# Differential-attention scores and combine reworked: one PSUM tile per 64-row sub-head, probabilities transposed before the value products

A Trainium2 kernel in Tile, reviewed for correctness before it was run.

## The reference

~~~python
import math
import jax, jax.numpy as jnp
from jax import lax
import numpy as np
D_MODEL = 2048
BATCH = 1
SEQ = 256
DEPTH = 1
MOBA_HEADS = 8
MOBA_HEAD_DIM = 128
MOBA_WIDTH = MOBA_HEADS * MOBA_HEAD_DIM
MOBA_BLOCK = 256
MOBA_TOPK = 3
MOBA_Q_CHUNK = 32
DIFF_HEADS = 8
DIFF_QK_DIM = 64
DIFF_V_DIM = 2 * DIFF_QK_DIM
DIFF_QK_WIDTH = DIFF_HEADS * 2 * DIFF_QK_DIM
DIFF_WIDTH = DIFF_HEADS * DIFF_V_DIM
DIFF_Q_BLOCK = 128
ROPE_THETA = 10000.0
FFN_HIDDEN = ((8 * D_MODEL + 3 * 256 - 1) // (3 * 256)) * 256
LN_EPS = 1e-5
RMS_EPS = 1e-5
DEEPNORM_ALPHA = (2.0 * DEPTH) ** 0.25
DEEPNORM_BETA = (8.0 * DEPTH) ** -0.25
IN_SIZES = (MOBA_WIDTH, MOBA_WIDTH, MOBA_WIDTH,
            DIFF_QK_WIDTH, DIFF_QK_WIDTH, DIFF_WIDTH,
            D_MODEL, D_MODEL)
IN_COLS = sum(IN_SIZES)
IN_SPLITS = tuple(int(s) for s in np.cumsum(IN_SIZES)[:-1])
kernel_name = 'moba_diffattn_gated_deepnorm_block'
def _rope(t, pos):
    d = t.shape[-1]
    half = d // 2
    inv_freq = ROPE_THETA ** (-jnp.arange(half, dtype=jnp.float32) * 2.0 / d)
    ang = pos.astype(jnp.float32)[:, None] * inv_freq[None, :]
    shape = (pos.shape[0],) + (1,) * (t.ndim - 3) + (half,)
    cos = jnp.cos(ang).reshape(shape)
    sin = jnp.sin(ang).reshape(shape)
    tf = t.astype(jnp.float32)
    t1, t2 = tf[..., :half], tf[..., half:]
    return jnp.concatenate([t1 * cos - t2 * sin, t2 * cos + t1 * sin], axis=-1).astype(t.dtype)
def _layer_norm(t, g, b):
    tf = t.astype(jnp.float32)
    mu = jnp.mean(tf, axis=-1, keepdims=True)
    var = jnp.mean(jnp.square(tf - mu), axis=-1, keepdims=True)
    return ((tf - mu) * lax.rsqrt(var + LN_EPS) * g.astype(jnp.float32) + b.astype(jnp.float32)).astype(t.dtype)
def _moba_attention(q, k, v):
    B, S, H, Dh = q.shape
    nb = -(-S // MOBA_BLOCK)
    s_pad = nb * MOBA_BLOCK
    pad = ((0, 0), (0, s_pad - S), (0, 0), (0, 0))
    qh = jnp.pad(q, pad).astype(jnp.float32).transpose(0, 2, 1, 3)
    kb = jnp.pad(k, pad).astype(jnp.float32).transpose(0, 2, 1, 3).reshape(B, H, nb, MOBA_BLOCK, Dh)
    vb = jnp.pad(v, pad).astype(jnp.float32).transpose(0, 2, 1, 3).reshape(B, H, nb, MOBA_BLOCK, Dh)
    k_mean = jnp.mean(kb, axis=3)
    gate = jnp.einsum('bhsd,bhnd->bhsn', qh, k_mean)
    q_blk = jnp.arange(s_pad) // MOBA_BLOCK
    past = jnp.arange(nb)[None, :] < q_blk[:, None]
    gate = jnp.where(past[None, None], gate, -jnp.inf)
    topk = min(MOBA_TOPK, nb)
    _, sel = lax.top_k(gate, topk)
    sel_valid = jnp.arange(topk)[None, :] < q_blk[:, None]
    C = MOBA_Q_CHUNK
    n_chunk = s_pad // C
    q_c = qh.reshape(B, H, n_chunk, C, Dh).transpose(2, 0, 1, 3, 4)
    sel_c = sel.reshape(B, H, n_chunk, C, topk).transpose(2, 0, 1, 3, 4)
    valid_c = sel_valid.reshape(n_chunk, C, topk)
    scale = Dh ** -0.5
    bi = jnp.arange(B)[:, None, None, None]
    hi = jnp.arange(H)[None, :, None, None]
    key_off = jnp.arange(MOBA_BLOCK)
    def chunk_fn(args):
        c, qc, selc, validc = args
        kg = kb[bi, hi, selc]
        vg = vb[bi, hi, selc]
        s_sel = jnp.einsum('bhcd,bhcjkd->bhcjk', qc, kg) * scale
        s_sel = jnp.where(validc[None, None, :, :, None], s_sel, -jnp.inf).reshape(B, H, C, topk * MOBA_BLOCK)
        blk = (c * C) // MOBA_BLOCK
        k_own = lax.dynamic_index_in_dim(kb, blk, axis=2, keepdims=False)
        v_own = lax.dynamic_index_in_dim(vb, blk, axis=2, keepdims=False)
        s_own = jnp.einsum('bhcd,bhkd->bhck', qc, k_own) * scale
        q_off = (c * C) % MOBA_BLOCK + jnp.arange(C)
        s_own = jnp.where(key_off[None, :] <= q_off[:, None], s_own, -jnp.inf)
        p = jax.nn.softmax(jnp.concatenate([s_sel, s_own], axis=-1), axis=-1)
        p_sel = p[..., :topk * MOBA_BLOCK].reshape(B, H, C, topk, MOBA_BLOCK)
        p_own = p[..., topk * MOBA_BLOCK:]
        return (jnp.einsum('bhcjk,bhcjkd->bhcd', p_sel, vg)
                + jnp.einsum('bhck,bhkd->bhcd', p_own, v_own))
    out = lax.map(chunk_fn, (jnp.arange(n_chunk), q_c, sel_c, valid_c))
    out = out.transpose(1, 0, 3, 2, 4).reshape(B, s_pad, H * Dh)
    return out[:, :S]
def _diff_attention(q, k, v, lam, subln_w, lam_init):
    B, S, H, _, dq = q.shape
    dv = v.shape[-1]
    qh = q.astype(jnp.float32).transpose(0, 2, 3, 1, 4)
    kh = k.astype(jnp.float32).transpose(0, 2, 3, 1, 4)
    vh = v.astype(jnp.float32).transpose(0, 2, 1, 3)
    nq = S // DIFF_Q_BLOCK
    q_blocks = qh.reshape(B, H, 2, nq, DIFF_Q_BLOCK, dq).transpose(3, 0, 1, 2, 4, 5)
    kpos = jnp.arange(S)
    scale = dq ** -0.5
    def block_fn(args):
        i, qb = args
        s = jnp.einsum('bhmqd,bhmkd->bhmqk', qb, kh) * scale
        qpos = i * DIFF_Q_BLOCK + jnp.arange(DIFF_Q_BLOCK)
        s = jnp.where(kpos[None, :] <= qpos[:, None], s, -jnp.inf)
        p = jax.nn.softmax(s, axis=-1)
        a = p[:, :, 0] - lam * p[:, :, 1]
        return jnp.einsum('bhqk,bhkd->bhqd', a, vh)
    o = lax.map(block_fn, (jnp.arange(nq), q_blocks))
    o = o.transpose(1, 0, 3, 2, 4).reshape(B, S, H, dv)
    o = o * lax.rsqrt(jnp.mean(jnp.square(o), axis=-1, keepdims=True) + RMS_EPS)
    o = o * subln_w.astype(jnp.float32) * (1.0 - lam_init)
    return o.reshape(B, S, H * dv)
def _mixer(h, w_in, lambda_qk, subln_w, w_branch_a, w_branch_b, w_out, lam_init):
    B, S, _ = h.shape
    pos = jnp.arange(S)
    z = h @ w_in
    qa, ka, va, qb, kb, vb, ga, gb = jnp.split(z, IN_SPLITS, axis=-1)
    qa = _rope(qa.reshape(B, S, MOBA_HEADS, MOBA_HEAD_DIM), pos)
    ka = _rope(ka.reshape(B, S, MOBA_HEADS, MOBA_HEAD_DIM), pos)
    va = va.reshape(B, S, MOBA_HEADS, MOBA_HEAD_DIM)
    y_a = _moba_attention(qa, ka, va).astype(h.dtype)
    lq = lambda_qk.astype(jnp.float32)
    lam = jnp.exp(jnp.sum(lq[0] * lq[1])) - jnp.exp(jnp.sum(lq[2] * lq[3])) + lam_init
    qb = _rope(qb.reshape(B, S, DIFF_HEADS, 2, DIFF_QK_DIM), pos)
    kb = _rope(kb.reshape(B, S, DIFF_HEADS, 2, DIFF_QK_DIM), pos)
    vb = vb.reshape(B, S, DIFF_HEADS, DIFF_V_DIM)
    y_b = _diff_attention(qb, kb, vb, lam, subln_w, lam_init).astype(h.dtype)
    m = jax.nn.sigmoid(ga) * (y_a @ w_branch_a) + jax.nn.sigmoid(gb) * (y_b @ w_branch_b)
    return m @ w_out
def _swiglu(h, w_ffn_in, w_ffn_out):
    g, u = jnp.split(h @ w_ffn_in, 2, axis=-1)
    return (jax.nn.silu(g) * u) @ w_ffn_out
def setup_inputs(seed: int = 0) -> dict:
    key = jax.random.key(seed)
    ks = jax.random.split(key, 14)
    f32 = jnp.float32
    col_scale = np.ones((IN_COLS,), np.float32)
    starts = (0,) + IN_SPLITS
    for idx in (2, 5):
        col_scale[starts[idx]:starts[idx] + IN_SIZES[idx]] = DEEPNORM_BETA
    x = jax.random.normal(ks[0], (BATCH, SEQ, D_MODEL), f32)
    w_in = jax.random.normal(ks[1], (DEPTH, D_MODEL, IN_COLS), f32) * (D_MODEL ** -0.5) * jnp.asarray(col_scale)
    lambda_qk = 0.1 * jax.random.normal(ks[2], (DEPTH, 4, DIFF_QK_DIM), f32)
    diff_subln_w = 1.0 + 0.02 * jax.random.normal(ks[3], (DEPTH, DIFF_V_DIM), f32)
    w_branch_a = jax.random.normal(ks[4], (DEPTH, MOBA_WIDTH, D_MODEL), f32) * (MOBA_WIDTH ** -0.5) * DEEPNORM_BETA
    w_branch_b = jax.random.normal(ks[5], (DEPTH, DIFF_WIDTH, D_MODEL), f32) * (DIFF_WIDTH ** -0.5) * DEEPNORM_BETA
    w_out = jax.random.normal(ks[6], (DEPTH, D_MODEL, D_MODEL), f32) * (D_MODEL ** -0.5) * DEEPNORM_BETA
    ln1_g = 1.0 + 0.02 * jax.random.normal(ks[7], (DEPTH, D_MODEL), f32)
    ln1_b = 0.02 * jax.random.normal(ks[8], (DEPTH, D_MODEL), f32)
    w_ffn_in = jax.random.normal(ks[9], (DEPTH, D_MODEL, 2 * FFN_HIDDEN), f32) * (D_MODEL ** -0.5) * DEEPNORM_BETA
    w_ffn_out = jax.random.normal(ks[10], (DEPTH, FFN_HIDDEN, D_MODEL), f32) * (FFN_HIDDEN ** -0.5) * DEEPNORM_BETA
    ln2_g = 1.0 + 0.02 * jax.random.normal(ks[11], (DEPTH, D_MODEL), f32)
    ln2_b = 0.02 * jax.random.normal(ks[12], (DEPTH, D_MODEL), f32)
    return {'x': x, 'w_in': w_in, 'lambda_qk': lambda_qk, 'diff_subln_w': diff_subln_w,
            'w_branch_a': w_branch_a, 'w_branch_b': w_branch_b, 'w_out': w_out,
            'ln1_g': ln1_g, 'ln1_b': ln1_b, 'w_ffn_in': w_ffn_in, 'w_ffn_out': w_ffn_out,
            'ln2_g': ln2_g, 'ln2_b': ln2_b}
def reference(x, w_in, lambda_qk, diff_subln_w, w_branch_a, w_branch_b, w_out,
              ln1_g, ln1_b, w_ffn_in, w_ffn_out, ln2_g, ln2_b):
    h = x
    for l in range(DEPTH):
        lam_init = 0.8 - 0.6 * math.exp(-0.3 * l)
        mix = _mixer(h, w_in[l], lambda_qk[l], diff_subln_w[l], w_branch_a[l], w_branch_b[l], w_out[l], lam_init)
        h = _layer_norm(DEEPNORM_ALPHA * h + mix, ln1_g[l], ln1_b[l])
        h = _layer_norm(DEEPNORM_ALPHA * h + _swiglu(h, w_ffn_in[l], w_ffn_out[l]), ln2_g[l], ln2_b[l])
    return h
_drawn_inputs = setup_inputs
def setup_inputs(seed=0):
    import zlib
    import numpy as np
    out = dict(_drawn_inputs(seed))
    spreads = {}
    factors = {'lambda_qk': 4.948,
     'diff_subln_w': 30.608,
     'w_branch_a': 9.238,
     'ln1_g': 7.632,
     'ln1_b': 7.705,
     'ln2_g': 24.874,
     'ln2_b': 24.727}
    for name, (base, spread) in spreads.items():
        noise = np.random.default_rng([zlib.crc32(name.encode()), seed]).standard_normal(out[name].shape)
        drawn = base * np.exp(spread * noise) if base else spread * noise
        out[name] = __import__('jax').numpy.asarray(drawn.astype(out[name].dtype))
    for name, factor in factors.items():
        out[name] = (out[name] * factor).astype(out[name].dtype)
    return out
~~~

## The kernel before

This version failed with a data race:

~~~text
PsumBankConflict: PSUM bank conflict (core 0): PE WRITE(sc_b0m0_0_1706) and the earlier PE WRITE(sc_b0m0_0_1706) both use PSUM bank 4, partitions 0-31, and nothing orders them: the earlier instruction is PE instruction #969 and engine PE is only synchronized with PE instructions through #876. PSUM collision: two Tensor Engine matmuls from different row tiles (stationary operands at SBUF partitions 0 and 64, tiling mode 64x128) write the same PSUM bank quadrant (partitions 0-127 and 0-127) without ordering. The PE array runs different row tiles of one tiling mode concurrently; on trn2 this is NRT error 1004 (PSUM_COLLISION) at 4 or more fp32 columns per matmul and silently wrong sums at 1-2 columns. Order the two with a semaphore wait, or put them on different banks. (neuron-cc's scheduler fences such pairs, in a pass concourse does not run; Tile serializes the accesses to each PSUM bank.)
Prior Instruction I-1707 :  PE Matmult wait:S[Activation_49]>=128 out=[dt.float32@sc_b0m0_0_1706_set:[[512, 128], [1, 128]]] in=[dt.float32@qkB0_1241_set+1024:[[2048, 64], [1, 128]], dt.float32@qkB0_1241_set:[[2048, 64], [1, 128]]] start_tensor_calc=True stop_tensor_calc=True tile_size=(64, 128) tile_position=(0, 0) 
[cut]
~~~

~~~python
import math
from contextlib import ExitStack
import numpy as np
import concourse.bass as bass
import concourse.tile as tile
from concourse import mybir
from concourse.masks import make_identity, make_causal_mask
from concourse._compat import with_exitstack
F32 = mybir.dt.float32
F32R = mybir.dt.float32r
AF = mybir.ActivationFunctionType
ALU = mybir.AluOpType
AX = mybir.AxisListType
P = 128
S = 256
NM = S // P
D = 2048
KD = D // P
HEADS = 8
HD = 128
WIDTH = HEADS * HD
HALF_A = 64
HALF_B = 32
FFN = 5632
KF = FFN // P
N = 512
NB_Z = 20
NB_D = D // N
NB_F = FFN // N
LN_EPS = 1e-5
RMS_EPS = 1e-5
ALPHA = 2.0 ** 0.25
LAM_INIT = 0.8 - 0.6 * math.exp(-0.3 * 0)
SCALE_A = 128.0 ** -0.5
SCALE_B = 64.0 ** -0.5
MASK = -1e30
@with_exitstack
def decoder_block(ctx, tc, xT, x, wz, lam_qk, subln, wa, wb, wo, g1, b1, wf, wfo, g2, b2,
                  cs_a, cs_b, out):
    nc = tc.nc
    const = ctx.enter_context(tc.tile_pool(name="const", bufs=1))
    wp = ctx.enter_context(tc.tile_pool(name="wp", bufs=8))
    big = ctx.enter_context(tc.tile_pool(name="big", bufs=12))
    sp = ctx.enter_context(tc.tile_pool(name="sp", bufs=8))
    sm = ctx.enter_context(tc.tile_pool(name="sm", bufs=8))
    ps = ctx.enter_context(tc.tile_pool(name="ps", bufs=4, space=bass.MemoryType.PSUM))
    def bigt(shape, dt, name):
        return big.tile([P] + shape, dt, tag="big", name=name)
    def scr(name):
        return sp.tile([P, N], F32, tag="s", name=name)
    def small(name, n=4):
        return sm.tile([P, n], F32, tag="sm%d" % n, name=name)
    def acc(name):
        return ps.tile([P, N], F32, tag="acc", name=name)
    def tmp(name):
        return ps.tile([P, N], F32, tag="tmp", name=name)
    def split(src, hi, lo):
        nc.scalar.copy(hi, src)
        nc.vector.tensor_sub(lo, src, hi)
    def weights(src, name, first=False):
        raw = wp.tile([P, 2 * 1024], F32, tag="raw", name="raw_" + name, bufs=3)
        if first:
            for i in range(2):
                nc.sync.dma_start(raw[:, i * 1024:(i + 1) * 1024], src[:, i * 1024:(i + 1) * 1024])
        else:
            nc.sync.dma_start(raw, src)
        res = []
        for i in range(2):
            wh = wp.tile([P, 2, N], F32R, tag="wh", name="wh%d_%s" % (i, name))
            wl = wp.tile([P, 2, N], F32R, tag="wl", name="wl%d_%s" % (i, name))
            part = raw[:, i * 1024:(i + 1) * 1024].rearrange("p (a n) -> p a n", n=N)
            split(part, wh, wl)
            res.append((wh, wl))
        return res
    def mm3(ac, xh, xl, wh, wl, start, stop):
        nc.tensor.matmul(ac, xh, wh, start=start, stop=False)
        nc.tensor.matmul(ac, xh, wl, start=False, stop=False)
        nc.tensor.matmul(ac, xl, wh, start=False, stop=stop)
    def product(src, kts, stat, name, m_split=False, first=False, mid=None):
        accs = [acc("acc_%s_%d" % (name, m)) for m in range(NM)]
        done = []
        for c in range(kts // 4):
            pairs = weights(src[:, c * 2048:(c + 1) * 2048], "%s_%d" % (name, c), first and c == 0)
            for i, (wh, wl) in enumerate(pairs):
                for a in range(2):
                    kt = c * 4 + i * 2 + a
                    done.append((kt, wh[:, a, :], wl[:, a, :]))
                    if not m_split:
                        for m in range(NM):
                            xh, xl = stat(m, kt)
                            mm3(accs[m], xh, xl, wh[:, a, :], wl[:, a, :], kt == 0, kt == kts - 1)
                    else:
                        xh, xl = stat(0, kt)
                        mm3(accs[0], xh, xl, wh[:, a, :], wl[:, a, :], kt == 0, kt == kts - 1)
        if m_split:
            if mid is not None:
                mid(accs[0])
            for kt, wh, wl in done:
                xh, xl = stat(1, kt)
                mm3(accs[1], xh, xl, wh, wl, kt == 0, kt == kts - 1)
        return accs
    xh = [None] * NM
    xl = [None] * NM
    xth = bigt([KD // 2, S], F32R, "xth0"), bigt([KD // 2, S], F32R, "xth1")
    xtl = bigt([KD // 2, S], F32R, "xtl0"), bigt([KD // 2, S], F32R, "xtl1")
    for q in range(8):
        xs = scr("xs%d" % q)
        nc.scalar.dma_start(xs, xT[:, q * N:(q + 1) * N])
        v = xs.rearrange("p (a t) -> p a t", t=S)
        h, o = q // 4, (q % 4) * 2
        split(v, xth[h][:, o:o + 2, :], xtl[h][:, o:o + 2, :])
    def stat_x(m, kt):
        h, o = kt // 8, kt % 8
        return xth[h][:, o, m * P:(m + 1) * P], xtl[h][:, o, m * P:(m + 1) * P]
    csa = const.tile([P, NM, 3, HALF_A], F32, name="csa")
    csb = const.tile([P, NM, 3, HALF_B], F32, name="csb")
    lq = const.tile([P, 4, 64], F32, name="lq")
    w8 = const.tile([P, HD], F32, name="w8")
    def bcast(ap, n):
        return bass.AP(tensor=ap.tensor, offset=ap.offset, ap=[[0, P], [1, n]])
    ident = const.tile([P, P], F32, name="ident")
    cmask = const.tile([P, P], F32, name="cmask")
    mhalf = const.tile([P, 4], F32, name="mhalf")
    lam = const.tile([P, 4], F32, name="lam")
    def constants():
        nc.scalar.dma_start(csa, cs_a)
        nc.scalar.dma_start(csb, cs_b)
        nc.scalar.dma_start(lq.rearrange("p a b -> p (a b)"), bcast(lam_qk, 256))
        nc.scalar.dma_start(w8, bcast(subln, HD))
        make_identity(nc, ident)
        make_causal_mask(nc, cmask, MASK)
        nc.gpsimd.memset(mhalf, -0.5)
        nc.gpsimd.tensor_scalar(w8, w8, 1.0 - LAM_INIT, None, op0=ALU.mult)
        pr = scr("lam_pr")
        nc.vector.tensor_mul(pr[:, 0:64], lq[:, 0, :], lq[:, 1, :])
        nc.vector.tensor_mul(pr[:, 64:128], lq[:, 2, :], lq[:, 3, :])
        nc.vector.tensor_reduce(lam[:, 0:2], pr[:, 0:128].rearrange("p (a b) -> p a b", b=64), axis=AX.X, op=ALU.add)
        nc.scalar.activation(lam[:, 2:4], lam[:, 0:2], AF.Exp)
        nc.vector.tensor_sub(lam[:, 0:1], lam[:, 3:4], lam[:, 2:3])
        nc.vector.tensor_scalar(lam[:, 0:1], lam[:, 0:1], -LAM_INIT, None, op0=ALU.add)
    def rsqrt_of(dst, src, scale, eps):
        nc.gpsimd.tensor_scalar(dst, src, scale, eps, op0=ALU.mult, op1=ALU.add)
        n = dst.shape[-1]
        nc.gpsimd.tensor_tensor(dst, dst, mhalf[:, 0:n], op=ALU.pow)
    def rope(ac, m, cs, half, name):
        nh = N // (2 * half)
        z = ac.rearrange("p (h t d) -> p h t d", t=2, d=half)
        a = scr("ra_" + name)
        b = scr("rb_" + name)
        av = a.rearrange("p (h t d) -> p (h t) d", t=2, d=half)
        zv = ac.rearrange("p (h t d) -> p (h t) d", t=2, d=half)
        bv = b.rearrange("p (h t d) -> p h t d", t=2, d=half)
        def tab(i, n):
            return cs[:, m, i:i + 1, :].to_broadcast([P, n, half])
        nc.vector.tensor_tensor(av, zv, tab(0, 2 * nh), op=ALU.mult)
        nc.vector.tensor_tensor(bv[:, :, 0, :], z[:, :, 1, :], tab(2, nh), op=ALU.mult)
        nc.vector.tensor_tensor(bv[:, :, 1, :], z[:, :, 0, :], tab(1, nh), op=ALU.mult)
        nc.gpsimd.tensor_add(a, a, b)
        return a
    def transposed(src, name):
        t = tmp("tp_" + name)
        for h in range(4):
            nc.tensor.transpose(t[:, h * P:(h + 1) * P], src[:, h * P:(h + 1) * P], ident)
        return t
    def qk_block(blk, cs, half, qk, w, name):
        accs = product(wz[blk], KD, stat_x, name, first=(blk == 0))
        if blk == 0:
            constants()
        for m in range(NM):
            r = rope(accs[m], m, cs, half, "%s_%d" % (name, m))
            t = transposed(r, "%s_%d" % (name, m))
            nc.scalar.copy(qk[:, w, :, m * P:(m + 1) * P], t.rearrange("p (h q) -> p h q", q=P))
    def v_block(blk, v, g, name):
        accs = product(wz[blk], KD, stat_x, name)
        for m in range(NM):
            nc.scalar.copy(v[:, m, g * N:(g + 1) * N], accs[m])
    mask_b = cmask.rearrange("p (o k) -> p o k", o=1)
    def softmax(sc, nh, kw, scale, name):
        s = scr("s_" + name)
        scv = sc[:, :nh * kw].rearrange("p (h k) -> p h k", k=kw)
        sv = s[:, :nh * kw].rearrange("p (h k) -> p h k", k=kw)
        if kw > P:
            nc.scalar.copy(sv[:, :, :kw - P], scv[:, :, :kw - P])
        nc.vector.tensor_tensor(sv[:, :, kw - P:], scv[:, :, kw - P:],
                                mask_b.to_broadcast([P, nh, P]), op=ALU.add)
        mx = small("mx_" + name)
        nc.vector.tensor_reduce(mx[:, :nh], sv, axis=AX.X, op=ALU.max)
        nc.vector.tensor_scalar(mx[:, :nh], mx[:, :nh], -scale, None, op0=ALU.mult)
        sums = small("sum_" + name)
        for h in range(nh):
            nc.scalar.activation(sv[:, h, :], sv[:, h, :], AF.Exp, bias=mx[:, h:h + 1], scale=scale,
                                 accum_out=sums[:, h:h + 1])
        nc.vector.reciprocal(sums[:, :nh], sums[:, :nh])
        return sv, sums
    def scale_rows(sv, r, nh, kw):
        nc.gpsimd.tensor_tensor(sv, sv, r[:, :nh].rearrange("p (h o) -> p h o", o=1).to_broadcast([P, nh, kw]),
                                op=ALU.mult)
    def scores(qk, sub, m, heads, name):
        kw = (m + 1) * P
        t = tmp("sc_" + name)
        for i, (h, r0, rn) in enumerate(heads):
            nc.tensor.matmul(t[:, i * kw:(i + 1) * kw], qk[r0:r0 + rn, 0, h, m * P:(m + 1) * P],
                             qk[r0:r0 + rn, 1, h, 0:kw], start=True, stop=True)
        return t
    def p_transposed(p0, p1, name):
        t = tmp("pt_" + name)
        nc.tensor.transpose(t[:, 0:P], p0, ident)
        nc.tensor.transpose(t[:, P:2 * P], p1[:, 0:P], ident)
        nc.tensor.transpose(t[:, 2 * P:3 * P], p1[:, P:2 * P], ident)
        pt = scr("pT_" + name)
        nc.scalar.copy(pt[:, :3 * P], t[:, :3 * P])
        return pt
    def attn_a(g, qk, v, yh, yl):
        nm = "a%d" % g
        s0, r0 = softmax(scores(qk, 1, 0, [(h, 0, P) for h in range(4)], nm + "m0"), 4, P, SCALE_A, nm + "m0")
        scale_rows(s0, r0, 4, P)
        for hp in range(2):
            n1 = "%sm1_%d" % (nm, hp)
            s1, r1 = softmax(scores(qk, 1, 1, [(2 * hp + i, 0, P) for i in range(2)], n1), 2, S, SCALE_A, n1)
            scale_rows(s1, r1, 2, S)
            y = tmp("y_" + n1)
            for i in range(2):
                h = 2 * hp + i
                pt = p_transposed(s0[:, h, :], s1[:, i, :], "%s_%d" % (n1, i))
                hc = slice((g * 4 + h) * HD, (g * 4 + h + 1) * HD)
                nc.tensor.matmul(y[:, i * S:(i + 1) * S], v[:, 0, hc], pt[:, 0:S], start=True, stop=False)
                nc.tensor.matmul(y[:, i * S + P:(i + 1) * S], v[:, 1, hc], pt[:, S:S + P], start=False, stop=True)
            hs = slice(g * 4 + 2 * hp, g * 4 + 2 * hp + 2)
            split(y.rearrange("p (h q) -> p h q", q=S), yh[:, hs, :], yl[:, hs, :])
    def combine(sv, r, nh, kw):
        c = small("cb")
        rv = r[:, :2 * nh].rearrange("p (h t) -> p h t", t=2)
        nc.vector.tensor_scalar(c[:, :nh].rearrange("p (h o) -> p h o", o=1), rv[:, :, 1:2], lam[:, 0:1], None,
                                op0=ALU.mult)
        ev = sv.rearrange("p (h t) k -> p h t k", t=2)
        for h in range(nh):
            nc.vector.tensor_scalar(ev[:, h, 0, :], ev[:, h, 0, :], rv[:, h, 0:1], None, op0=ALU.mult)
            nc.vector.scalar_tensor_tensor(ev[:, h, 0, :], ev[:, h, 1, :], c[:, h:h + 1], ev[:, h, 0, :],
                                           op0=ALU.mult, op1=ALU.add)
        return ev
    def attn_b(g, qk, v, yh, yl):
        nm = "b%d" % g
        o = [None, None]
        for m in range(NM):
            o[m] = None
        a0 = []
        for hp in range(2):
            n0 = "%sm0_%d" % (nm, hp)
            hl = [(2 * hp + i, 64 * t, 64) for i in range(2) for t in range(2)]
            s0, r0 = softmax(scores(qk, 2, 0, hl, n0), 4, P, SCALE_B, n0)
            a0.append(combine(s0, r0, 2, P))
        o = [tmp("o_%s_%d" % (nm, m)) for m in range(NM)]
        for h in range(4):
            n1 = "%sm1_%d" % (nm, h)
            hl = [(h, 64 * t, 64) for t in range(2)]
            s1, r1 = softmax(scores(qk, 2, 1, hl, n1), 2, S, SCALE_B, n1)
            a1 = combine(s1, r1, 1, S)
            pt = p_transposed(a0[h // 2][:, h % 2, 0, :], a1[:, 0, 0, :], n1)
            hc = slice((g * 4 + h) * HD, (g * 4 + h + 1) * HD)
            oc = slice(h * HD, (h + 1) * HD)
            nc.tensor.matmul(o[0][:, oc], pt[:, 0:P], v[:, 0, hc], start=True, stop=True)
            nc.tensor.matmul(o[1][:, oc], pt[:, P:2 * P], v[:, 0, hc], start=True, stop=False)
            nc.tensor.matmul(o[1][:, oc], pt[:, 2 * P:3 * P], v[:, 1, hc], start=False, stop=True)
        for m in range(NM):
            ss = small("ss_%s_%d" % (nm, m))
            on = scr("on_%s_%d" % (nm, m))
            for h in range(4):
                oc = slice(h * HD, (h + 1) * HD)
                nc.scalar.activation(on[:, oc], o[m][:, oc], AF.Square, accum_out=ss[:, h:h + 1])
            rsqrt_of(ss[:, :4], ss[:, :4], 1.0 / HD, RMS_EPS)
            for h in range(4):
                oc = slice(h * HD, (h + 1) * HD)
                nc.vector.scalar_tensor_tensor(on[:, oc], o[m][:, oc], ss[:, h:h + 1], w8, op0=ALU.mult,
                                               op1=ALU.mult)
            t = transposed(on, "on_%s_%d" % (nm, m))
            tv = t.rearrange("p (h q) -> p h q", q=P)
            split(tv, yh[:, g * 4:(g + 1) * 4, m * P:(m + 1) * P], yl[:, g * 4:(g + 1) * 4, m * P:(m + 1) * P])
    ys = {}
    for kind, base, cs, half, fn in (("A", 0, csa, HALF_A, attn_a), ("B", 6, csb, HALF_B, attn_b)):
        v = bigt([NM, WIDTH], F32, "v" + kind)
        yh = bigt([HEADS, S], F32R, "yh" + kind)
        yl = bigt([HEADS, S], F32R, "yl" + kind)
        ys[kind] = (yh, yl)
        for g in range(2):
            qk = bigt([2, 4, S], F32, "qk%s%d" % (kind, g))
            qk_block(base + g, cs, half, qk, 0, "q%s%d" % (kind, g))
            qk_block(base + 2 + g, cs, half, qk, 1, "k%s%d" % (kind, g))
            v_block(base + 4 + g, v, g, "v%s%d" % (kind, g))
            fn(g, qk, v, yh, yl)
    def stat_y(kind):
        yh, yl = ys[kind]
        return lambda m, kt: (yh[:, kt, m * P:(m + 1) * P], yl[:, kt, m * P:(m + 1) * P])
    mth, mtl = [], []
    for j in range(NB_D):
        sg = {}
        for kind, base in (("A", 12), ("B", 16)):
            accs = product(wz[base + j], KD, stat_x, "g%s%d" % (kind, j))
            for m in range(NM):
                sg[kind, m] = scr("sg%s%d_%d" % (kind, j, m))
                nc.scalar.activation(sg[kind, m], accs[m], AF.Sigmoid)
        if j == 0:
            for m in range(NM):
                mth.append(bigt([KD, P], F32R, "mth%d" % m))
                mtl.append(bigt([KD, P], F32R, "mtl%d" % m))
        for kind, w in (("A", wa), ("B", wb)):
            accs = product(w[j], HEADS, stat_y(kind), "br%s%d" % (kind, j))
            for m in range(NM):
                nc.vector.tensor_mul(sg[kind, m], sg[kind, m], accs[m])
        for m in range(NM):
            nc.gpsimd.tensor_add(sg["A", m], sg["A", m], sg["B", m])
            t = transposed(sg["A", m], "m%d_%d" % (j, m))
            split(t.rearrange("p (h q) -> p h q", q=P), mth[m][:, 4 * j:4 * j + 4, :], mtl[m][:, 4 * j:4 * j + 4, :])
    hres = [bigt([D], F32, "hres%d" % m) for m in range(NM)]
    lng = bigt([D], F32, "ln1g")
    lnb = bigt([D], F32, "ln1b")
    for m in range(NM):
        nc.scalar.dma_start(hres[m], x[m * P:(m + 1) * P, :])
    nc.scalar.dma_start(lng, bcast(g1, D))
    nc.scalar.dma_start(lnb, bcast(b1, D))
    stats = [const.tile([P, 4, 6], F32, name="stats%d" % m) for m in range(NM)]
    def residual(m, j, ac):
        cs_ = slice(j * N, (j + 1) * N)
        nc.vector.scalar_tensor_tensor(hres[m][:, cs_], hres[m][:, cs_], ALPHA, ac, op0=ALU.mult, op1=ALU.add)
        nc.vector.bn_stats(stats[m][:, j, :], hres[m][:, cs_])
    def norm(m, g, b, name, sink):
        mv = small("mv_" + name, 2)
        nc.vector.bn_aggr(mv, stats[m])
        rs = small("rs_" + name, 2)
        rsqrt_of(rs[:, 0:1], mv[:, 1:2], 1.0, LN_EPS)
        nc.vector.scalar_tensor_tensor(rs[:, 1:2], mv[:, 0:1], -1.0, rs[:, 0:1], op0=ALU.mult, op1=ALU.mult)
        for j in range(4):
            c = slice(j * N, (j + 1) * N)
            h = hres[m][:, c]
            if j % 2 == 0:
                nc.vector.scalar_tensor_tensor(h, h, mv[:, 0:1], g[:, c], op0=ALU.subtract, op1=ALU.mult)
                nc.vector.scalar_tensor_tensor(h, h, rs[:, 0:1], b[:, c], op0=ALU.mult, op1=ALU.add)
            else:
                nc.scalar.activation(h, h, AF.Identity, bias=rs[:, 1:2], scale=rs[:, 0:1])
                nc.gpsimd.tensor_mul(h, h, g[:, c])
                nc.gpsimd.tensor_add(h, h, b[:, c])
            sink(m, j, h)
    hth = [None] * NM
    htl = [None] * NM
    def sink1(m, j, h):
        t = transposed(h, "h%d_%d" % (m, j))
        split(t.rearrange("p (h q) -> p h q", q=P), hth[m][:, 4 * j:4 * j + 4, :], htl[m][:, 4 * j:4 * j + 4, :])
    def stat_m(m, kt):
        return mth[m][:, kt, :], mtl[m][:, kt, :]
    def ln1(m):
        hth[m] = bigt([KD, P], F32R, "hth%d" % m)
        htl[m] = bigt([KD, P], F32R, "htl%d" % m)
        norm(m, lng, lnb, "ln1_%d" % m, sink1)
    for j in range(NB_D):
        last = j == NB_D - 1
        def mid(ac):
            residual(0, NB_D - 1, ac)
            ln1(0)
        accs = product(wo[j], KD, stat_m, "o%d" % j, m_split=last, mid=mid)
        if not last:
            for m in range(NM):
                residual(m, j, accs[m])
        else:
            residual(1, j, accs[1])
            ln1(1)
    def stat_h(m, kt):
        return hth[m][:, kt, :], htl[m][:, kt, :]
    act = []
    for j in range(NB_F):
        if j % 2 == 0:
            act.append(bigt([8, S], F32, "act%d" % (j // 2)))
        ga = product(wf[2 * j], KD, stat_h, "fg%d" % j, m_split=(j == 0))
        ts_ = []
        for m in range(NM):
            t = scr("sl%d_%d" % (j, m))
            nc.scalar.activation(t, ga[m], AF.Sigmoid)
            nc.vector.tensor_mul(t, t, ga[m])
            ts_.append(t)
        ua = product(wf[2 * j + 1], KD, stat_h, "fu%d" % j)
        for m in range(NM):
            nc.vector.tensor_mul(ts_[m], ts_[m], ua[m])
            t = transposed(ts_[m], "ac%d_%d" % (j, m))
            nc.scalar.copy(act[j // 2][:, 4 * (j % 2):4 * (j % 2) + 4, m * P:(m + 1) * P],
                           t.rearrange("p (h q) -> p h q", q=P))
    lng2 = bigt([D], F32, "ln2g")
    lnb2 = bigt([D], F32, "ln2b")
    nc.scalar.dma_start(lng2, bcast(g2, D))
    nc.scalar.dma_start(lnb2, bcast(b2, D))
    oacc = {}
    for m in range(NM):
        for j in range(NB_D):
            oacc[m, j] = (acc if m == 0 else tmp)("oacc%d_%d" % (m, j))
    TAIL = 4
    done = []
    def sink2(m, j, h):
        nc.sync.dma_start(out[m * P:(m + 1) * P, j * N:(j + 1) * N], h)
    def ffn_mm(m, kt, j, w):
        ah, al, pairs = w
        wh, wl = pairs[j // 2]
        mm3(oacc[m, j], ah[:, m * P:(m + 1) * P], al[:, m * P:(m + 1) * P], wh[:, j % 2, :], wl[:, j % 2, :],
            kt == 0, kt == KF - 1)
    for kt in range(KF):
        pairs = weights(wfo[kt * P:(kt + 1) * P, :], "fo%d" % kt)
        ahl = sp.tile([P, 2, S], F32R, tag="s", name="ahl%d" % kt)
        ah, al = ahl[:, 0, :], ahl[:, 1, :]
        split(act[kt // 8][:, kt % 8, :], ah, al)
        w = (ah, al, pairs)
        if kt < KF - TAIL:
            for m in range(NM):
                for j in range(NB_D):
                    ffn_mm(m, kt, j, w)
        else:
            done.append((kt, w))
            for j in range(NB_D):
                ffn_mm(0, kt, j, w)
    for j in range(NB_D):
        residual(0, j, oacc[0, j])
    norm(0, lng2, lnb2, "ln2_0", sink2)
    for j in range(NB_D):
        for kt, w in done:
            ffn_mm(1, kt, j, w)
        residual(1, j, oacc[1, j])
    norm(1, lng2, lnb2, "ln2_1", sink2)
def _tables(half):
    inv = np.power(10000.0, (-np.arange(half, dtype=np.float32) * 2.0 / (2 * half)).astype(np.float64)).astype(np.float32)
    ang = (np.arange(S, dtype=np.float32)[:, None] * inv[None, :]).astype(np.float64)
    c, s = np.cos(ang).astype(np.float32), np.sin(ang).astype(np.float32)
    t = np.stack([c, s, -s], axis=1)
    return np.ascontiguousarray(t.reshape(NM, P, 3, half).transpose(1, 0, 2, 3))
def _blocks(w, order=None):
    k, c = w.shape
    t = w.reshape(k // P, P, c // N, N).transpose(2, 1, 0, 3)
    if order is not None:
        t = t[order]
    return np.ascontiguousarray(t).reshape(c // N, P, (k // P) * N)
def kernel(x, w_in, lambda_qk, diff_subln_w, w_branch_a, w_branch_b, w_out,
           ln1_g, ln1_b, w_ffn_in, w_ffn_out, ln2_g, ln2_b):
    import concourse.bacc as bacc
    from concourse.bass_utils import run_bass_kernel_spmd
    a = {}
    x0 = np.asarray(x)[0]
    a["xT"] = np.ascontiguousarray(x0.T.reshape(KD, P, S).transpose(1, 0, 2)).reshape(P, KD * S)
    a["x"] = np.ascontiguousarray(x0)
    a["wz"] = _blocks(np.asarray(w_in)[0])
    a["lam_qk"] = np.ascontiguousarray(np.asarray(lambda_qk)[0]).reshape(1, 256)
    a["subln"] = np.ascontiguousarray(np.asarray(diff_subln_w)[0]).reshape(1, HD)
    a["wa"] = _blocks(np.asarray(w_branch_a)[0])
    a["wb"] = _blocks(np.asarray(w_branch_b)[0])
    a["wo"] = _blocks(np.asarray(w_out)[0])
    a["g1"] = np.ascontiguousarray(np.asarray(ln1_g))
    a["b1"] = np.ascontiguousarray(np.asarray(ln1_b))
    order = [k for j in range(NB_F) for k in (j, NB_F + j)]
    a["wf"] = _blocks(np.asarray(w_ffn_in)[0], order)
    a["wfo"] = np.ascontiguousarray(np.asarray(w_ffn_out)[0])
    a["g2"] = np.ascontiguousarray(np.asarray(ln2_g))
    a["b2"] = np.ascontiguousarray(np.asarray(ln2_b))
    a["cs_a"] = _tables(HALF_A)
    a["cs_b"] = _tables(HALF_B)
    nc = bacc.Bacc("TRN2", target_bir_lowering=False, num_devices=1)
    arrays, args = {}, []
    for n, v in a.items():
        arrays["in_" + n] = v
        args.append(nc.dram_tensor("in_" + n, v.shape, mybir.dt.from_np(v.dtype), kind="ExternalInput").ap())
    args.append(nc.dram_tensor("out_0", (S, D), F32, kind="ExternalOutput").ap())
    with tile.TileContext(nc) as tc:
        decoder_block(tc, *args)
    r = run_bass_kernel_spmd(nc, [arrays], core_ids=[0])
    return r.results[0]["out_0"].reshape(1, S, D)
~~~

## The change

The change separates the two score maps of differential attention so that row tile 0–63 and row tile 64–127 of the PE array each write their own PSUM tile. `diff_probs` computes both maps for a list of heads, runs one softmax per map and folds them into `p0 - lam*p1` through a simplified `combine`. `attn_b` then handles query block 1 two heads at a time, collects the four transposed probability tiles in `pts`, and only afterwards opens the two output accumulators. `scores` loses its row-range arguments and serves the MoBA branch alone.

~~~diff
--- before.py
+++ after.py
@@ -194,14 +194,14 @@
         return sv, sums
     def scale_rows(sv, r, nh, kw):
         nc.gpsimd.tensor_tensor(sv, sv, r[:, :nh].rearrange("p (h o) -> p h o", o=1).to_broadcast([P, nh, kw]),
                                 op=ALU.mult)
-    def scores(qk, sub, m, heads, name):
+    def scores(qk, m, heads, name):
         kw = (m + 1) * P
         t = tmp("sc_" + name)
-        for i, (h, r0, rn) in enumerate(heads):
-            nc.tensor.matmul(t[:, i * kw:(i + 1) * kw], qk[r0:r0 + rn, 0, h, m * P:(m + 1) * P],
-                             qk[r0:r0 + rn, 1, h, 0:kw], start=True, stop=True)
+        for i, h in enumerate(heads):
+            nc.tensor.matmul(t[:, i * kw:(i + 1) * kw], qk[:, 0, h, m * P:(m + 1) * P],
+                             qk[:, 1, h, 0:kw], start=True, stop=True)
         return t
     def p_transposed(p0, p1, name):
         t = tmp("pt_" + name)
         nc.tensor.transpose(t[:, 0:P], p0, ident)
@@ -211,13 +211,13 @@
         nc.scalar.copy(pt[:, :3 * P], t[:, :3 * P])
         return pt
     def attn_a(g, qk, v, yh, yl):
         nm = "a%d" % g
-        s0, r0 = softmax(scores(qk, 1, 0, [(h, 0, P) for h in range(4)], nm + "m0"), 4, P, SCALE_A, nm + "m0")
+        s0, r0 = softmax(scores(qk, 0, range(4), nm + "m0"), 4, P, SCALE_A, nm + "m0")
         scale_rows(s0, r0, 4, P)
         for hp in range(2):
             n1 = "%sm1_%d" % (nm, hp)
-            s1, r1 = softmax(scores(qk, 1, 1, [(2 * hp + i, 0, P) for i in range(2)], n1), 2, S, SCALE_A, n1)
+            s1, r1 = softmax(scores(qk, 1, [2 * hp, 2 * hp + 1], n1), 2, S, SCALE_A, n1)
             scale_rows(s1, r1, 2, S)
             y = tmp("y_" + n1)
             for i in range(2):
                 h = 2 * hp + i
@@ -226,37 +226,37 @@
                 nc.tensor.matmul(y[:, i * S:(i + 1) * S], v[:, 0, hc], pt[:, 0:S], start=True, stop=False)
                 nc.tensor.matmul(y[:, i * S + P:(i + 1) * S], v[:, 1, hc], pt[:, S:S + P], start=False, stop=True)
             hs = slice(g * 4 + 2 * hp, g * 4 + 2 * hp + 2)
             split(y.rearrange("p (h q) -> p h q", q=S), yh[:, hs, :], yl[:, hs, :])
-    def combine(sv, r, nh, kw):
+    def combine(s0, r0, s1, r1, nh):
         c = small("cb")
-        rv = r[:, :2 * nh].rearrange("p (h t) -> p h t", t=2)
-        nc.vector.tensor_scalar(c[:, :nh].rearrange("p (h o) -> p h o", o=1), rv[:, :, 1:2], lam[:, 0:1], None,
-                                op0=ALU.mult)
-        ev = sv.rearrange("p (h t) k -> p h t k", t=2)
+        nc.vector.tensor_scalar(c[:, :nh], r1[:, :nh], lam[:, 0:1], None, op0=ALU.mult)
         for h in range(nh):
-            nc.vector.tensor_scalar(ev[:, h, 0, :], ev[:, h, 0, :], rv[:, h, 0:1], None, op0=ALU.mult)
-            nc.vector.scalar_tensor_tensor(ev[:, h, 0, :], ev[:, h, 1, :], c[:, h:h + 1], ev[:, h, 0, :],
+            nc.vector.tensor_scalar(s0[:, h, :], s0[:, h, :], r0[:, h:h + 1], None, op0=ALU.mult)
+            nc.vector.scalar_tensor_tensor(s0[:, h, :], s1[:, h, :], c[:, h:h + 1], s0[:, h, :],
                                            op0=ALU.mult, op1=ALU.add)
-        return ev
+        return s0
+    def diff_probs(qk, m, heads, name):
+        kw = (m + 1) * P
+        t = [tmp("sc%d_%s" % (u, name)) for u in range(2)]
+        for i, h in enumerate(heads):
+            for u in range(2):
+                r = slice(64 * u, 64 * u + 64)
+                nc.tensor.matmul(t[u][:, i * kw:(i + 1) * kw], qk[r, 0, h, m * P:(m + 1) * P],
+                                 qk[r, 1, h, 0:kw], start=True, stop=True)
+        (s0, r0), (s1, r1) = (softmax(t[u], len(heads), kw, SCALE_B, "%s_%d" % (name, u)) for u in range(2))
+        return combine(s0, r0, s1, r1, len(heads))
     def attn_b(g, qk, v, yh, yl):
         nm = "b%d" % g
-        o = [None, None]
-        for m in range(NM):
-            o[m] = None
-        a0 = []
+        a0 = diff_probs(qk, 0, range(4), nm + "m0")
+        pts = []
         for hp in range(2):
-            n0 = "%sm0_%d" % (nm, hp)
-            hl = [(2 * hp + i, 64 * t, 64) for i in range(2) for t in range(2)]
-            s0, r0 = softmax(scores(qk, 2, 0, hl, n0), 4, P, SCALE_B, n0)
-            a0.append(combine(s0, r0, 2, P))
+            n1 = "%sm1_%d" % (nm, hp)
+            a1 = diff_probs(qk, 1, [2 * hp, 2 * hp + 1], n1)
+            for i in range(2):
+                pts.append(p_transposed(a0[:, 2 * hp + i, :], a1[:, i, :], "%s_%d" % (n1, i)))
         o = [tmp("o_%s_%d" % (nm, m)) for m in range(NM)]
-        for h in range(4):
-            n1 = "%sm1_%d" % (nm, h)
-            hl = [(h, 64 * t, 64) for t in range(2)]
-            s1, r1 = softmax(scores(qk, 2, 1, hl, n1), 2, S, SCALE_B, n1)
-            a1 = combine(s1, r1, 1, S)
-            pt = p_transposed(a0[h // 2][:, h % 2, 0, :], a1[:, 0, 0, :], n1)
+        for h, pt in enumerate(pts):
             hc = slice((g * 4 + h) * HD, (g * 4 + h + 1) * HD)
             oc = slice(h * HD, (h + 1) * HD)
             nc.tensor.matmul(o[0][:, oc], pt[:, 0:P], v[:, 0, hc], start=True, stop=True)
             nc.tensor.matmul(o[1][:, oc], pt[:, P:2 * P], v[:, 0, hc], start=True, stop=False)
~~~

## The check

The check is the build for the chip, then a run in the instruction-level simulator with its race detector on. The run must end, and the outputs must be finite and agree with the reference within bounds. The ways it can end:

A. it passes
B. a data race: two accesses to the same memory (SBUF, PSUM or DRAM) that nothing orders, a PSUM bank conflict among them
C. a semaphore race: a wait that different increments can meet, or an increment or clear that is not ordered with a wait and can change what the wait sees
D. deadlock or hang: instructions wait on each other for ever, whether the build finds the cycle, the simulator stops, or the run times out
E. NaN or inf turns up in an output or on the way
F. wrong values: finite, but they differ from the reference by more than the check allows
G. a read of memory that was never written or still holds another tile's data, or an access out of bounds
H. the build refuses the kernel: no space, an operand or instruction that the hardware rules do not allow, or a check of the builder such as low-precision accumulation
I. the chip stops the program with an error

## The review, before the run

**PSUM row tiles (the fault of the previous version).** `t = [tmp("sc%d_%s" % (u, name)) for u in range(2)]` gives each `u` its own tile. A `[P, N]` fp32 tile is 2 KiB, one bank. With `r = slice(64 * u, 64 * u + 64)`, every matmul into `t[0]` comes from row tile 0 and every matmul into `t[1]` from row tile 64. Inside one tile's life, two row tiles therefore never meet in a bank. The Trainium skill's PSUM page requires exactly this of concurrent row tiles.

**Bank reuse between tiles.** A slot last written from row tile 64 may next hold a tile written from row tile 0.
- Each score tile is read by DVE (`tensor_tensor` with the mask), and for `kw > P` also by ACT (`nc.scalar.copy`). Both readers cover all heads, so they wait for the last matmul.
- The next owner's first matmul waits for those readers, so PE is ordered behind its own earlier write.
- Transposes and `o` tiles are likewise fully read before release.

**PSUM slots.** `acc` and `tmp` take 4 banks each, 8 in all. In code order `tmp` holds two score tiles, then one `pt_` at a time. At the end it holds `o[0]` and `o[1]`, then `o[1]` and one transpose, two of four. Opening `o` after all `pts` keeps it out of the score phase.

**Slots of tag "s" (8).** At the worst point these are live: `a0` (1), the first pair's `pT` (2), the second pair's `s0` and `s1` (2). After `combine` frees `s1`, two more `pT` arrive: 1 + 4 + 1 = 6. Strict rotation would be a worry, because `a0` and the last `pT` are more than eight tiles apart. Slots come from a free pool, however. The unchanged `big` tag already keeps `xth0` alive past twelve later tiles, and that version built.

**Small tiles.** One `diff_probs` uses two `mx`, two `sum` and one `cb`: five of eight.

**Shapes.** Block 0 has 4 heads × 128 columns and block 1 has 2 × 256, both 512. `range(4)` supports `len` and iteration, and the generator unpacks into two pairs. `a0[:, 2 * hp + i, :]` and `a1[:, i, :]` name the same head, and `pts` has order 0..3, matching `hc` and `oc`.

**Combine arithmetic.** `lam[:, 0:1]` holds exp(s23) − exp(s01) − LAM_INIT, which is −lam. So `c = r1 * (-lam)`, then `s0*r0 + s1*c` is p0 − lam·p1. The rows are disjoint per head, and all tiles are written before they are read.

**Output groups.** For `o[1]` each head runs start then accumulate before the next head's start. A later start clears only written-bits, and the finished columns keep their data. The start=True score matmuls on disjoint columns are safe for the same reason.

**Code not reached by the earlier run.** The reported race was at PE #969. Counting matmuls and transposes (664 for branch A, 208 for the first B q and k, 96 for v) puts it at the second B score matmul. MoBA thus ran without a race report, but everything later is unproven and was read:
- RMS norm: Square with accumulate, then `(ss/HD + eps)^-0.5`, then `w8`, already scaled by 0.8.
- `big` peaks at exactly 12 twice: x, y and m tiles; later h, act and hres.
- `wh` and `wl` hold exactly 8 in the `m_split` products and in the FFN tail (4 k-tiles × 2).
- `oacc` takes all 8 banks, and no transpose follows it.
- FFN block order `(j, NB_F + j)` matches gate and up; `act[kt // 8][:, kt % 8]` matches 4j+h, and the unwritten half of `act5` is never read.
- LayerNorm's two forms agree algebraically.

**Numerics.** Attention is fp32, and the projections use three hi/lo float32r products. With S = 256 there is a single MoBA block, so causal attention is right. The mask of −1e30 stays finite and its exponent gives 0.

**Least trusted place.** `nc.gpsimd.tensor_tensor(dst, dst, mhalf[:, 0:n], op=ALU.pow)` with the norms after it, because it built but had not run when the earlier version stopped. In the changed code it is the reuse of a bank across row tiles, closed by the reader waits above.

A 83%, B 5%, C 1%, D 3%, E 1%, F 4%, G 1%, H 2%, I 0%

Forecast: A.

## The result

The version passed the check.

## Why

The printed failure was one bank fed by two row tiles. The old `scores` put heads at rows 0–63 and 64–127 into one tile `t`, and the detector named a pair in `sc_b0m0_0`, with stationary operands at SBUF partitions 0 and 64 and nothing ordering them. Both accesses were on PE, and no wait stood between them.

**Score banks.** `t = [tmp("sc%d_%s" % (u, name)) for u in range(2)]` with `r = slice(64 * u, 64 * u + 64)` ties each row tile to its own tile. A `[P, N]` fp32 tile is 2 KiB, one bank. The two maps may overlap in the PE array because they write different banks. Allocating one tile and giving each `u` its own columns would bring the old fault back, since the rule goes by bank and quadrant. The failing run and this one, both under the detector, decide this point.

**The same bank in a later life.** A slot may go from a row-64 writer to a row-0 writer. Between them stand the readers in `softmax`: the masked `tensor_tensor` for every head and, for `kw > P`, the `nc.scalar.copy` of the left columns. Together they read every column, so the release waits for the last score matmul, and the next owner's first matmul waits for the release.

**PSUM slots.** `tmp` has four banks. Two score tiles live together, a `pt_` tile follows, and in code order `o` is first written after all four `pts`, so at the end the two `o` tiles, then `o[1]` and one transpose, need two. Keeping the value products inside the head loop would have left two banks for scores and transposes. Whether that would still have run is not run.

**SBUF slots.** Tag `s` has eight. A generous count in code order gives six: `a0`, the second pair's `s0` and four `pT` tiles, although the last `pT` is written only after the transposes have read the other two. In code order `a0` stays live across eight later tiles of the tag; slots come back to a free pool, so no later tile has to take its slot.

**Accumulation in `o[1]`.** Per head, `start=True, stop=False` is followed at once by the `start=False` matmul, and Tile issues the writes to one bank of one tile in code order. Issuing all four starts first and all four additions after would break it: on trn2 each start clears the written-bits of the bank, so heads 0 to 2 would lose the first key block.

**Arithmetic.** `lam[:, 0:1]` holds −lam, so `c` is `r1 * (-lam)` and the `scalar_tensor_tensor` adds `s1*c` to `s0*r0`. Swapping `r0` and `r1`, or the sign, would give finite wrong values. `a0[:, 2 * hp + i, :]` pairs with `a1[:, i, :]`, and `enumerate(pts)` gives the `h` used by `hc` and `oc`.

**Not settled.** The pass does not show which physical banks the tiles took, nor how close the outputs lie to the bounds. Code behind the earlier stop (RMS norm, gates, both layer norms, FFN) is supported by this one run and by reading; no run leaves any of it out.

## On a chip

The simulator's race detector covers the bank rule, which the Trainium skill's PSUM page describes as error 1004 or silently wrong sums on trn2; whether a chip run of this schedule is clean is not run. The skill's ScalarE page reports measured `exp` errors up to 165 ULP from the activation tables. Nothing shown tells how GpSimd's `pow` or the float32r hi/lo split behaves on silicon.

## The review in hindsight

The forecast was right. The deciding step was "every matmul into `t[0]` comes from row tile 0 and every matmul into `t[1]` from row tile 64", followed by the check of what separates two owners of one bank. The second half covers what happens when a slot changes hands.

One detail is off. The review says its count "puts it at the second B score matmul". The tool calls #969 "the earlier instruction" of the pair, and the printed prior instruction has `tile_position=(0, 0)`. With 664 + 208 + 96 = 968 PE instructions before it in code order, #969 is the first B score matmul, and the second, from row tile 64, is the first that could collide with it; the line naming the later instruction is cut. The use made of the count, that code after that point had not yet been proven, stands.

Its least trusted place, the GpSimd `pow` and the norms after it, was a fair choice: that code was unchanged, but the earlier run had stopped before it.

## What to carry to other kernels

When matmuls of one tiling mode use different row tiles and write the same bank quadrant, give each row tile its own PSUM bank or put a semaphore wait or an explicit drain between them; disjoint columns of one bank quadrant are not enough. Then check the bank's next owner too: in Tile the release of the old tile depends on all its accessors, the matmuls that wrote it included, so that the release orders PE behind its own earlier write. When a fix moves past a race, read everything behind the old stopping point as code that has not run.
